# A change to a kernel

A Trainium2 kernel in raw Bass. Each change is traced through the code before it is run; then its result is given, and at the end why.

## The inputs

From the reference program:

~~~python
D_MODEL = 1024
BATCH = 1
SEQ = 256
DEPTH = 1
SSD_EXPAND = 2
D_INNER = SSD_EXPAND * D_MODEL
SSD_HEAD_DIM = 64
SSD_HEADS = D_INNER // SSD_HEAD_DIM
SSD_GROUPS = 8
SSD_STATE = 128
SSD_CONV = 5
SSD_CHUNK = 128
CONV_DIM = D_INNER + 2 * SSD_GROUPS * SSD_STATE
ATTN_HEAD_DIM = 64
ATTN_Q_HEADS = D_MODEL // ATTN_HEAD_DIM
ATTN_KV_HEADS = 4
ATTN_WIDTH = ATTN_Q_HEADS * ATTN_HEAD_DIM
KV_WIDTH = ATTN_KV_HEADS * ATTN_HEAD_DIM
WINDOW = 128
BLOCK = 128
N_BUCKETS = 32
MAX_DISTANCE = 128
D_FF = 4 * D_MODEL
EPS = 1e-6
IN_SPLITS = (D_INNER, CONV_DIM, 2 * SSD_HEADS, ATTN_WIDTH, KV_WIDTH, KV_WIDTH, 2 * D_MODEL)
N_IN = sum(IN_SPLITS)
GRID_W = 64
N_HEADS = 8
HEAD_DIM = 64
ATTN_WIDTH_2 = N_HEADS * HEAD_DIM
CONV_WIDTH = D_MODEL // 2
CONV_K = 3
WIN_ROWS_MAX = 8
WIN_COLS = 16
Q_COL_BLOCK = 16
KEY_COL_SPAN = 32
D_FF_2 = 4 * D_MODEL
NEG_INF = -1e30
PROJ_SPLITS = [ATTN_WIDTH_2, ATTN_WIDTH_2, ATTN_WIDTH_2, CONV_WIDTH, CONV_WIDTH, CONV_WIDTH, D_MODEL]
def setup_inputs(seed=0):
    out = dict(first_inputs(seed))
    for name, value in second_inputs(seed + 1).items():
        if name != "x":
            out[name + "_2"] = value
    return out
def setup_inputs(seed=0):
    import zlib
    import numpy as np
    out = dict(_drawn_inputs(seed))
    spreads = {}
    factors = {'attn_sink': 8.0,
     'norm1_g_2': 4.884,
     'q_norm_g_2': 64.0,
     'k_norm_g_2': 64.0,
     'norm2_g_2': 35.408,
     'rpb_2': 8.0}
    for name, (base, spread) in spreads.items():
        noise = np.random.default_rng([zlib.crc32(name.encode()), seed]).standard_normal(out[name].shape)
        drawn = base * np.exp(spread * noise) if base else spread * noise
        out[name] = __import__('jax').numpy.asarray(drawn.astype(out[name].dtype))
    for name, factor in factors.items():
        out[name] = (out[name] * factor).astype(out[name].dtype)
    return out
~~~

## The kernel

This version passes the check below. Parts that the changes do not touch are left out, as marked.

~~~python
import math
from contextlib import ExitStack
import concourse.bass as bass
from concourse import mybir
F32 = mybir.dt.float32
F32R = mybir.dt.float32r
I32 = mybir.dt.int32
ALU = mybir.AluOpType
ACT = mybir.ActivationFunctionType
AX_X = mybir.AxisListType.X
P = 128
TOK = 256
RT = TOK // P
D = 1024
# ... lines 15 to 20 left out
GW = D_INNER // GROUPS
# ... lines 22 to 34 left out
GRID_W = 64
XROW2 = TOK + 2
RAW_RING = 3
SPLIT_RING = 3
AHEAD = 2
PIECE = 2048
# ... lines 41 to 48 left out
S_WO = 51
S_MI = 55
S_MO = 71
S_Q2 = 87
# ... lines 53 to 60 left out
S_WO2 = 111
S_MI2 = 115
S_MO2 = 131
SLOTS = 147
# ... lines 65 to 85 left out
    for name, first, form, count in STRETCHES:
# ... lines 87 to 96 left out
def build(nc, w_stream, w_dt, x_in, params_in, table_in, onehot_in, gate_bias_in, post_in, rpb_in,
          rel_scratch, out):
    slots = slot_table()
    ctx = ExitStack()
    with ctx:
        base = (nc.sbuf_base + 31) // 32 * 32
        def at(name, shape, offset, dt=F32):
            return nc.alloc_sbuf_tensor_at(name, shape, dt, offset=base + offset)
# ... lines 105 to 110 stand in the diff
            return params[:, first:first + width]
        ident = param("ident")
        flip = param("flip")
        tri = param("tri").rearrange("p (m k) -> p m k", m=4)
        gain = param("gain").rearrange("p (n k) -> p n k", n=4)
# ... lines 116 to 135 left out
        ssq = scratch("ssq", [P, 4])
        root = scratch("root", [P, 2])
        rstd = scratch("rstd", [P, 2])
        row_scale = scratch("row_scale", [P, 3, 2])
# ... lines 140 to 145 left out
        ht_hi = at("ht_hi", [P, 8, TOK], 83968, F32R)
        ht_lo = at("ht_lo", [P, 8, TOK], 92160, F32R)
# ... lines 148 to 150 left out
        g_post = at("g_post", [P, 2, D], 108544)
# ... lines 152 to 186 left out
        x_state = at("x_state", [P, 2, GW], 210784)
        yt_hi = at("yt_hi", [P, 16, TOK], 116736, F32R)
        yt_lo = at("yt_lo", [P, 16, TOK], 133120, F32R)
        ff_hi = at("ff_hi", [P, 32, TOK], 116736, F32R)
# ... lines 191 to 196 stand in the diff
        cb2 = at("cb2", [P, 4, TOK], 137216)
        cc2 = at("cc2", [P, 4, TOK], 141312)
        acc2 = at("acc2", [P, 4, TOK], 145408)
        z2 = at("z2", [P, 4, XROW2], 149504)
# ... lines 201 to 210 left out
        ps = ctx.enter_context(nc.psum_tensor("ps", [P, 8, 512], F32))
        def sem(name):
            return ctx.enter_context(nc.semaphore(name))
        landed = [sem(f"piece_landed{i}") for i in range(RAW_RING)]
        hi_ready, lo_ready, piece_done = sem("hi_ready"), sem("lo_ready"), sem("piece_done")
# ... lines 216 to 223 left out
        ssq_ready, meansq_ready, root_ready = sem("ssq_ready"), sem("meansq_ready"), sem("root_ready")
        hn_ready, turned_hi, x_ready = sem("hn_ready"), sem("turned_hi"), sem("x_ready")
# ... lines 226 to 239 left out
        square_ready, ff_hi_ready, ff_ready = (
# ... lines 241 to 248 left out
        uses, fills, where = [0] * 8, [0] * 8, {}
        def ready(eng, key):
            eng.wait_ge(*where[key][2])
        def emptied(eng, key):
            eng.wait_ge(drained[where[key][0]], where[key][1] + 1)
        def drain_of(key):
            return drained[where[key][0]], 1
        def bank(key):
            return where[key][0]
        block = ctx.enter_context(nc.Block())
        @block.tensor
        def _(pe):
            def claim(key, b):
                if uses[b]:
                    pe.wait_ge(drained[b], uses[b])
                where[key] = [b, uses[b], None]
                uses[b] += 1
            def fill_of(key):
                b = where[key][0]
                fills[b] += 1
                where[key][2] = (filled[b], fills[b])
                return filled[b], 1
            def three(o, act_hi, act_lo, hi, lo, weights_still, first, last):
                pairs = ([(hi, act_hi), (hi, act_lo), (lo, act_hi)] if weights_still
                         else [(act_hi, hi), (act_hi, lo), (act_lo, hi)])
                for n, (still, moving) in enumerate(pairs):
                    ins = pe.matmul(o, still, moving, start=first and n == 0, stop=last and n == 2,
                                    skip_group_check=True)
                return ins
# ... lines 278 to 285 stand in the diff
                hi, lo = w_hi[s % SPLIT_RING], w_lo[s % SPLIT_RING]
                turned_first, key = hi_first[name]
                bank0 = 2 * pair[0]
                if opens:
                    claim((name, chunk, 0), bank0), claim((name, chunk, 1), bank0 + 1)
                if form == "tok":
                    regions = [(h, True, ps[:, bank0 + h, :], slice(h * P, h * P + P), slice(0, 512))
# ... lines 293 to 296 left out
                def product(o, act, w, kt, tokens, cols, first, last):
                    k, c = 4 * part + kt, slice(kt * 512 + cols.start, kt * 512 + cols.stop)
                    a, b = act[:, k, tokens], w[:, c]
                    return pe.matmul(o, a if form == "tok" else b, b if form == "tok" else a, start=first, stop=last,
                                     skip_group_check=True)
                for kt in range(4):
                    if kt % 2 == 0:
                        pe.wait_ge(turned_hi, turned_first + 2 * part + kt // 2 + 1)
                    for h, lead, o, tokens, cols in regions:
                        product(o, ht_hi, hi, kt, tokens, cols, opens and lead and kt == 0, False)
                        product(o, ht_hi, lo, kt, tokens, cols, False, False)
                emptied(pe, (key, 2 * part)), emptied(pe, (key, 2 * part + 1))
                for h, lead, o, tokens, cols in regions:
                    for kt in range(4):
                        ins = product(o, ht_lo, hi, kt, tokens, cols, False, closes and kt == 3)
                    if closes and h == 0 and (form == "tok" or not lead):
                        ins.then_inc(*fill_of((name, chunk, 0)))
                ins.then_inc(piece_done, 1)
# ... lines 315 to 320 stand in the diff
                pe.wait_ge(lo_ready, s + 1)
                if name in hi_first and chunk == 0 and form != "acc":
                    stream_hi_first(s)
                    return
                if form == "acc":
                    a_hi, a_lo = gathered[name]
                    tiles = [(n, r) for r in range(RT) for n in range(2)] if closes else \
                        [(n, r) for n in range(2) for r in range(RT)]
                    if name in hi_first and part == 0:
# ... lines 330 to 332 left out
                        pe.wait_ge(turned_hi, turned_first + 1)
                        for n, r in tiles:
                            for kt in range(2):
                                cols = slice(kt * 1024 + n * 512, kt * 1024 + n * 512 + 512)
# ... lines 337 to 340 left out
                        for n, r in tiles:
                            for kt in range(2):
                                cols = slice(kt * 1024 + n * 512, kt * 1024 + n * 512 + 512)
                                ins = pe.matmul(ps[:, 2 * n + r, :], a_lo[:, kt, r * P:r * P + P], hi[:, cols],
                                                start=False, stop=False, skip_group_check=True)
                        ins.then_inc(piece_done, 1)
                        return
                    for n, r in tiles:
# ... lines 349 to 351 left out
                        for kt in range(2):
                            k = 2 * part + kt
                            cols = slice(kt * 1024 + n * 512, kt * 1024 + n * 512 + 512)
# ... lines 355 to 363 left out
                if form == "dt":
                    b = 2 * pair[0]
                    claim("dt", b)
                    for k in range(8):
                        cols = slice(k * 64, k * 64 + 64)
# ... lines 369 to 405 left out
            def turn_pairs(name, source, count, first=0):
                for j in range(first, first + count):
# ... lines 408 to 415 left out
                    ins.then_inc(*fill_of(key))
            def turn_rows(name, source, part_ready):
                for r in range(RT):
                    for j in range(4):
# ... lines 420 to 423 left out
                        for i in range(2):
                            f = (2 * j + i) * P
                            ins = pe.transpose(ps[:, 4 + j, i * TOK + r * P:i * TOK + r * P + P],
                                               source[:, r, f:f + P], ident)
                        if r:
                            ins.then_inc(*fill_of(key))
            def norm_turn(j):
# ... lines 431 to 441 stand in the diff
                        pe.wait_ge(mixed_ready, 4 * j + 2 * r + q // 2 + 1)
                turn_rows(f"mix{j}", gates if j == 0 else gates2, part_ready)
            def scores(name, a, q_tile, k_tile):
                r = a // (4 if name == "a1" else 2)
                claim((name + "s", a, 0), 4)
                claim((name + "s", a, 1), 5)
                for h in range(2):
                    for e in range(2):
# ... lines 450 to 453 left out
                        if h:
                            ins.then_inc(*fill_of((name + "s", a, e)))
            def prob_turn(name, a, half, logit):
# ... lines 457 to 465 left out
                ins.then_inc(*fill_of(key))
# ... lines 467 to 532 left out
            def cumulate():
                claim("cum", 5)
                pe.wait_ge(adt_wide_ready, 1)
                for u in range(4):
                    pe.matmul(ps[:, 5, u * P:u * P + P], adt_wide[:, u].rearrange("p q h -> p (q h)"),
                              tri[:, u % 2], start=True, stop=False)
                    ins = pe.matmul(ps[:, 5, u * P:u * P + P], ndt_wide[:, u].rearrange("p q h -> p (q h)"),
                                    ident, start=False, stop=True)
                ins.then_inc(*fill_of("cum"))
            def ssd_cb(g):
# ... lines 543 to 546 left out
                ins.then_inc(*fill_of(("cb", g)))
            def ssd_across(g):
# ... lines 549 to 553 left out
                ins.then_inc(*fill_of(("off", g)))
            def ssd_between(s):
# ... lines 556 to 562 left out
            norm_turn(0)
            for s in range(SLOTS):
                name, form, chunk, part, opens, closes = slots[s]
                if name == "ao" and opens:
                    emptied(pe, ("a1o", 7))
# ... lines 568 to 583 stand in the diff
                    pe.wait_ge(row_one, 1)
                    claim("rel", 4)
                    pe.matmul(ps[0:Q_HEADS, 4, :], table[:, :], onehot[:, :], start=True,
                              stop=True).then_inc(*fill_of("rel"))
# ... lines 588 to 595 left out
                if s == S_DT + 1:
# ... lines 597 to 601 left out
                    ins.then_inc(*fill_of("dt_turn"))
# ... lines 603 to 620 left out
                    for j in range(2 * (s - 36), 2 * (s - 36) + 2):
                        pe.wait_ge(y_normed, j + 1)
                        turn_pairs("yt", xtok, 1, j)
                if s == S_WO - 1:
# ... lines 625 to 632 stand in the diff
                    for r in range(RT):
                        ins = pe.transpose(ps[:, 4, r * P:r * P + P], scale_wide[:, r, :], ident)
                    ins.then_inc(*fill_of("scale"))
                if s == 92:
# ... lines 637 to 662 left out
        def _(sp):
# ... lines 664 to 666 left out
            for s in range(SLOTS):
                if s >= RAW_RING:
                    sp.wait_ge(lo_ready, s - RAW_RING + 1)
                if s == S_DT:
                    sp.dma_start(raw[s % RAW_RING][:, 0:512], w_dt).then_inc(landed[s % RAW_RING], 16)
                else:
                    sp.dma_start(raw[s % RAW_RING][:, :], w_stream[piece_of[s]]).then_inc(
# ... lines 674 to 682 left out
        def width(s):
            return 512 if s == S_DT else PIECE
        @block.scalar
        def _(act):
            chain = [0]
            def link(ins):
                chain[0] += 1
                ins.then_inc(act_chain, 1)
# ... lines 691 to 699 stand in the diff
                    if j == 0:
                        act.wait_ge(x_landed[r], 16)
                        junk_out = x[:, r, :]
                    else:
                        junk_out = hn[:, r, :]
                    act.activation(junk_out, source[:, r, :], ACT.Square,
                                   accum_out=ssq[:, r:r + 1]).then_inc(ssq_ready, 1)
            def take_root(count, rows=slice(0, RT)):
                act.wait_ge(meansq_ready, count)
                act.activation(root[:, rows], rstd[:, rows], ACT.Sqrt).then_inc(root_ready, 1)
            turned = [0]
            def turned_hi_gain(name, j, dest, column):
                ready(act, (name, j))
                for i in range(2):
                    ins = act.activation(dest[:, 2 * j + i, :],
                                         ps[:, bank((name, j)), i * TOK:i * TOK + TOK],
                                         ACT.Copy, scale=column(2 * j + i))
                ins.then_inc(turned_hi, 1)
            def mix_hi(j):
                for q in range(4):
                    ready(act, (f"mix{j}", q))
# ... lines 721 to 734 stand in the diff
                for h in range(4):
                    ins = act.activation(logit[k][:, h, :], logit[k][:, h, :], ACT.Exp,
                                         bias=soft[:, k, 1, h:h + 1], accum_out=soft[:, k, 3, h:h + 1])
                if sink:
                    ins = act.activation(soft[:, k, 4, :], soft[:, k, 2, :], ACT.Exp)
                ins.then_inc(exp_ready, 1)
            def decay_exps(g, c):
                for d, dest in enumerate((decay[g % 2][c], decay_back[c])):
# ... lines 743 to 748 left out
                    act.activation(dest[:, :, :], ps[:, 5 + d, :].rearrange("p (h l) -> p h l", h=PER_GROUP),
                                   ACT.Exp).then_inc(*drain_of(key))
            def values_hi(a):
                r, tile = a // 4, 2 * (a % 4)
                ready(act, ("a1o", a))
                act.activation(ot_hi[:, tile:tile + 2, r * P:r * P + P],
                               ps[:, 7, 0:2 * P].rearrange("p (h i) -> p h i", h=2),
                               ACT.Copy).then_inc(ot_hi_ready, 1)
            def prob_out(name, a, half, prob_t):
                key = (name + "p", a, half)
                ready(act, key)
                act.activation(prob_t[a % 2][:, :, 2 * half:2 * half + 2, :],
                               ps[:, 6 + half, :].rearrange("p (j h i) -> p j h i", j=2, h=2),
                               ACT.Copy).then_inc(*drain_of(key))
            def feed_forward(name, c):
                first = 8 * (name == "mi2") + c
                for half in range(2):
                    key = (name, c, half)
                    ready(act, key)
                    if c or name == "mi2":
                        act.wait_ge(ff_ready, 2 * first - 1 + half)
                    act.activation(ff_tmp[half][:, :], ps[:, bank(key), :], ACT.Relu).then_inc(*drain_of(key))
                for half in range(2):
                    act.wait_ge(square_ready, 2 * first + half + 1)
                    act.activation(ff_hi[:, 4 * c + 2 * half:4 * c + 2 * half + 2, :],
                                   ff_tmp[half][:, :].rearrange("p (a b) -> p a b", a=2),
                                   ACT.Copy).then_inc(ff_hi_ready, 1)
            norm(0, x_first)
            take_root(1)
            split_hi(0)
            act.wait_ge(first_params_landed, 16)
            for j in range(4):
# ... lines 781 to 788 stand in the diff
                    act.activation(rel_row[:, :], ps[0:Q_HEADS, 4, :], ACT.Copy).then_inc(*drain_of("rel"))
                if s == 1:
                    act.wait_ge(params_landed, 16)
                    act.activation(a_pos[:, :], param("a_log"), ACT.Exp).then_inc(a_ready, 1)
                if name == "q" and closes:
                    for half in range(2):
                        ready(act, ("q", chunk, half))
                        f = 4 * chunk + 2 * half
                        act.activation(q_t[:, f:f + 2, ::-1],
                                       ps[:, bank(("q", chunk, half)), :].rearrange("p (a b) -> p a b", a=2),
                                       ACT.Copy).then_inc(*drain_of(("q", chunk, half)))
                if name == "kv" and closes:
                    for half, dest in enumerate((k_t, v_tok)):
                        ready(act, ("kv", 0, half))
                        act.activation(dest[:, :, :],
                                       ps[:, bank(("kv", 0, half)), :].rearrange("p (a b) -> p a b", a=2),
                                       ACT.Copy).then_inc(*drain_of(("kv", 0, half)))
# ... lines 806 to 831 left out
                if name == "xbc" and closes:
# ... lines 833 to 848 left out
                    for i in range(4):
# ... lines 850 to 852 left out
                        act.activation(conv_acc[k][:, i, :], conv_in[k][:, i, PAD:PAD + TOK], ACT.Identity,
                                       scale=conv_w[:, 2, f:f + 1], bias=conv_b[:, f:f + 1]).then_inc(conv_tap0, 1)
# ... lines 855 to 861 left out
                if 0 <= s - 28 < GROUPS:
                    g = s - 28
                    act.wait_ge(gated, g + 1)
                    for c in range(RT):
                        if g or c:
                            act.wait_ge(gsq_ready, 2 * g + c)
                        act.activation(junk[:, :], xtok[:, c, g * GW:g * GW + GW], ACT.Square,
                                       accum_out=gstat[:, 0, 2 * g + c:2 * g + c + 1]).then_inc(gsq_ready, 1)
                if 0 <= s - 26 < GROUPS:
# ... lines 871 to 875 left out
                    act.activation(cb[:, :, :], ps[:, 7, 0:2 * P].rearrange("p (c l) -> p c l", c=2),
                                   ACT.Copy).then_inc(*drain_of(key))
                    decay_exps(g, 0)
                    decay_exps(g, 1)
                if 0 <= s - 27 < GROUPS:
                    key = ("state", s - 27)
                    ready(act, key)
                    act.activation(state[:, :, :], ps[:, 7, :].rearrange("p (a b) -> p a b", a=2),
                                   ACT.Copy).then_inc(*drain_of(key))
                if name == "z" and closes:
                    for r in range(RT):
                        key = ("z", chunk, r)
                        ready(act, key)
                        act.activation(zg[:, r, chunk * 512:chunk * 512 + 512], ps[:, bank(key), :],
                                       ACT.Silu).then_inc(*drain_of(key))
                if s == 35:
                    act.wait_ge(gmean_ready, 1)
                    act.activation(gstat[:, 2, :], gstat[:, 1, :], ACT.Sqrt).then_inc(groot_ready, 1)
# ... lines 894 to 898 left out
                if 36 <= s < 40:
                    for j in range(2 * (s - 36), 2 * (s - 36) + 2):
                        turned_hi_gain("yt", j, yt_hi, lambda f: ssd_gain[:, f:f + 1])
# ... lines 902 to 908 stand in the diff
                    norm(1, x)
                    take_root(4)
# ... lines 911 to 919 stand in the diff
                if name in ("q2", "k2") and closes:
                    part_of = 0 if name == "q2" else 1
                    if part_of == 0:
                        act.wait_ge(scale_ready, 2)
                    for r in range(RT):
                        key = (name, 0, r)
                        scale = row_scale[:, 0, r:r + 1]
# ... lines 927 to 931 left out
                        act.activation(ff_tmp[0][:, :], ps[:, bank(key), :],
                                       ACT.Square, scale=scale).then_inc(*drain_of(key))
                if s == S_K2 + 1:
                    act.wait_ge(hmean_ready, 1)
                    act.activation(hstat[:, 2, :], hstat[:, 1, :], ACT.Sqrt).then_inc(hroot_ready, 1)
                if name == "v2" and closes:
                    for r in range(RT):
                        ready(act, ("v2", 0, r))
                        act.activation(v2[:, r, :], ps[:, bank(("v2", 0, r)), :],
                                       ACT.Copy, scale=row_scale[:, 0, r:r + 1]).then_inc(*drain_of(("v2", 0, r)))
                if s == 93:
                    for j in range(4):
                        key = ("qk", j)
                        ready(act, key)
                        act.activation(qk2_t[:, 2 * j:2 * j + 2, ::-1 if j < 2 else 1],
                                       ps[:, bank(key), :].rearrange("p (a b) -> p a b", a=2),
                                       ACT.Copy, scale=qk_gain[:, j // 2:j // 2 + 1]).then_inc(*drain_of(key))
                if 0 <= s - 95 < 4:
                    exps(s - 95, logit2, 8, False)
                if 0 <= s - 97 < 4:
# ... lines 952 to 954 left out
                    act.activation(o2_hi[:, 2 * g:2 * g + 2, r * P:r * P + P],
                                   ps[:, 7, 0:2 * P].rearrange("p (h i) -> p h i", h=2),
                                   ACT.Copy).then_inc(ot_hi_ready, 1)
# ... lines 958 to 960 left out
                if s == S_CH2 + 2:
                    emptied(act, ("ch2", 0, 0)), emptied(act, ("ch2", 0, 1))
                    for i in range(4):
                        act.activation(acc2[:, i, :], z2[:, i, 1:1 + TOK], ACT.Copy,
                                       scale=conv_w2[:, 1, i:i + 1]).then_inc(tap2_ready, 1)
                if s == S_CH2 + 4:
                    act.wait_ge(conv2_ready, 1)
                    act.activation(co_hi[:, :, :], acc2[:, :, :], ACT.Copy).then_inc(co_hi_ready, 1)
                if name == "g2" and closes:
                    for r in range(RT):
# ... lines 971 to 975 left out
                        act.activation(gates2[:, r, chunk * 512:chunk * 512 + 512], ps[:, bank(key), :],
                                       ACT.Sigmoid, scale=row_scale[:, 0, r:r + 1]).then_inc(*drain_of(key))
                if s == S_WO2 - 1:
                    mix_hi(1)
# ... lines 980 to 985 stand in the diff
        @block.vector
        def _(dve):
            chain = [0]
            def link(ins):
                chain[0] += 1
                ins.then_inc(dve_chain, 1)
# ... lines 992 to 999 stand in the diff
            squares, roots, highs = [0], [0], [0]
            def root_of(wait_squares):
                squares[0] += wait_squares
                dve.wait_ge(ssq_ready, squares[0])
                mean(D, rstd[:, :], ssq[:, 0:2]).then_inc(meansq_ready, 1)
                roots[0] += 1
                dve.wait_ge(root_ready, roots[0])
                link(dve.reciprocal(rstd[:, :], root[:, :]))
# ... lines 1008 to 1018 left out
            def turned_lo_gain(name, j, hi, lo, column):
                highs[0] += 1
                dve.wait_ge(turned_hi, highs[0])
                for i in range(2):
                    f = 2 * j + i
                    ins = dve.scalar_tensor_tensor(lo[:, f, :], ps[:, bank((name, j)), i * TOK:i * TOK + TOK],
                                                   column(f), hi[:, f, :].bitcast(F32),
                                                   ALU.mult, ALU.subtract)
                ins.then_inc(*drain_of((name, j)))
            def mix_lo(j):
                for q in range(4):
                    highs[0] += 1
                    dve.wait_ge(turned_hi, highs[0])
                    key = (f"mix{j}", q)
                    dve.tensor_tensor(ht_lo[:, 2 * q:2 * q + 2, :],
# ... lines 1034 to 1063 stand in the diff
                        cols = slice(n * 512, n * 512 + 512)
                        ready(dve, (name, n, r))
                        if name == "mo2":
                            ins = dve.scalar_tensor_tensor(x[:, r, cols], ps[:, 2 * n + r, :],
                                                           row_scale[:, 1, r:r + 1], x[:, r, cols],
                                                           ALU.mult, ALU.add)
                        else:
                            ins = dve.tensor_tensor(x[:, r, cols], ps[:, 2 * n + r, :], x[:, r, cols], ALU.add)
                        ins.then_inc(*drain_of((name, n, r)))
            def softmax_max(name, a, logit, bias, sink):
# ... lines 1074 to 1076 left out
                for half in range(2):
                    key = (name + "s", a, half)
                    ready(dve, key)
                    dve.scalar_tensor_tensor(logit[k][:, 2 * half:2 * half + 2, :],
                                             ps[:, 4 + half, :].rearrange("p (h j) -> p h j", h=2),
                                             HD ** -0.5, bias(half), ALU.mult,
                                             ALU.add).then_inc(*drain_of(key))
# ... lines 1084 to 1179 left out
            def ssd_gate(g):
                cols = slice(g * GW, g * GW + GW)
# ... lines 1182 to 1215 left out
            def feed_forward(name, c):
# ... lines 1217 to 1221 left out
                for half in range(2):
                    dve.wait_ge(ff_hi_ready, 2 * first + half + 1)
                    f = 4 * c + 2 * half
                    dve.tensor_tensor(ff_lo[:, f:f + 2, :], ff_tmp[half][:, :].rearrange("p (a b) -> p a b", a=2),
                                      ff_hi[:, f:f + 2, :].bitcast(F32), ALU.subtract).then_inc(ff_ready, 1)
            def mix(j, dest, first, second):
                for r in range(RT):
                    for n in range(2):
# ... lines 1230 to 1234 left out
                        dve.tensor_tensor(own, ps[:, 2 * n + r, :], own, ALU.mult).then_inc(*drain_of(key))
                        emptied(dve, key)
                        emptied(dve, (first, n, r))
                        dve.tensor_tensor(a, a, b, ALU.add).then_inc(mixed_ready, 1)
            def gate_first(name, dest, half):
                for n in range(2):
                    for r in range(RT):
                        ready(dve, (name, n, r))
                        v = dest[:, r, half * D + n * 512:half * D + n * 512 + 512]
                        dve.tensor_tensor(v, ps[:, 2 * n + r, :], v, ALU.mult).then_inc(*drain_of((name, n, r)))
            norm_first(x_first)
            split_lo(0)
            dve.wait_ge(first_params_landed, 16)
            for j in range(4):
# ... lines 1249 to 1257 stand in the diff
                    dve.tensor_scalar(neg_sink[:, :], param("sink"), -1.0, None, ALU.mult)
                if s == S_DT:
                    ready(dve, "dt")
                    dve.tensor_copy(dt_feat[0:64, :], ps[0:64, bank("dt"), 0:TOK]).then_inc(*drain_of("dt"))
                if s == S_DT + 1:
# ... lines 1263 to 1266 left out
                    ins.then_inc(*drain_of("dt_turn"))
# ... lines 1268 to 1275 left out
                if s >= 11 and (s - 11) % 2 == 0 and (s - 11) // 2 < 6:
# ... lines 1277 to 1280 left out
                    dve.tensor_copy(dest, ps[:, 5, :]).then_inc(*drain_of(("turn", c, 1)))
# ... lines 1282 to 1317 left out
                if name == "gate" and closes:
# ... lines 1319 to 1322 left out
                    for r in range(RT):
# ... lines 1324 to 1326 left out
                        dve.tensor_tensor(v, ps[:, bank(key), :], v, ALU.add).then_inc(*drain_of(key))
                if s == 35:
                    dve.wait_ge(gsq_ready, 16)
                    mean(GW, gstat[:, 1, :], gstat[:, 0, :]).then_inc(gmean_ready, 1)
# ... lines 1331 to 1337 left out
                if 36 <= s < 40:
                    for j in range(2 * (s - 36), 2 * (s - 36) + 2):
                        turned_lo_gain("yt", j, yt_hi, yt_lo, lambda f: ssd_gain[:, f:f + 1])
                if s == S_SO - 1:
                    dve.wait_ge(gate_ready, 1)
                    gate_first("ao", gates, 1)
                if s == S_WO - 1:
                    mix(0, gates, "ao", "so")
# ... lines 1346 to 1352 stand in the diff
                    norm_scale()
# ... lines 1354 to 1362 stand in the diff
                    dve.wait_ge(scale_ready, 2)
                    dve.tensor_copy(scale_wide[:, :, :], row_scale[:, 0, :].unsqueeze(2).to_broadcast([P, RT, P])
                                    ).then_inc(wide_ready, 1)
                if s == S_Q2 + 1:
                    ready(dve, "scale")
                    dve.tensor_copy(scale_row[:, 0, :], ps[:, 4, 0:TOK]).then_inc(*drain_of("scale"))
                    emptied(dve, "scale")
                    link(dve.tensor_tensor(scale_row[:, 1, :], scale_row[:, 0, :], scale_row[:, 0, :], ALU.mult))
                if name in ("cb2", "cc2") and closes:
                    dest, power = (cb2, 0) if name == "cb2" else (cc2, 1)
                    for half in range(2):
                        key = (name, 0, half)
                        ready(dve, key)
                        dve.tensor_tensor(dest[:, 2 * half:2 * half + 2, :],
                                          ps[:, bank(key), :].rearrange("p (a b) -> p a b", a=2),
                                          scale_row[:, power, :].unsqueeze(1).to_broadcast([P, 2, TOK]),
                                          ALU.mult).then_inc(*drain_of(key))
                if name in ("q2", "k2") and closes:
                    part_of = 0 if name == "q2" else 1
                    for r in range(RT):
                        emptied(dve, (name, 0, r))
                        o = (2 * part_of + r) * HEADS2
                        dve.tensor_reduce(hstat[:, 0, o:o + HEADS2],
                                          ff_tmp[0][:, :].rearrange("p (h d) -> p h d", h=HEADS2), AX_X,
                                          ALU.add).then_inc(hsum_ready, 1)
                if s == S_K2 + 1:
                    dve.wait_ge(hsum_ready, 4)
                    mean(HD, hstat[:, 1, :], hstat[:, 0, :]).then_inc(hmean_ready, 1)
# ... lines 1391 to 1457 left out
        def _(pool):
            chain = [0]
            def link(ins):
                chain[0] += 1
                ins.then_inc(pool_chain, 1)
                pool.wait_ge(pool_chain, chain[0])
# ... lines 1464 to 1530 left out
            count = 0
# ... lines 1532 to 1547 left out
def packed(inputs):
# ... lines 1549 to 1571 left out
    stream = np.concatenate(parts)
# ... lines 1573 to 1578 left out
    at = np.arange(P)
# ... lines 1580 to 1582 left out
    cols = np.arange(GRID_W)[None, :]
# ... lines 1584 to 1628 left out
~~~

## The check

Each version is built for the chip and then run in the instruction-level simulator with its race detector on. The run must end, and the outputs must be finite and agree with the reference within bounds. A version can fail by a data race, a semaphore race, a deadlock, NaN or inf, wrong values, a read of memory that it has not written, or a refusal by the build. The simulator fills memory that was never written with NaN and refuses most reads of bytes that still belong to an earlier tile.

## Change 1, to the kernel above

~~~diff
--- before.py
+++ after.py
@@ -105,6 +105,10 @@
         raw = [at(f"raw{i}", [P, PIECE], 8192 * i) for i in range(RAW_RING)]
         w_hi = [at(f"w_hi{i}", [P, PIECE], 24576 + 8192 * i, F32R) for i in range(SPLIT_RING)]
         w_lo = [at(f"w_lo{i}", [P, PIECE], 49152 + 8192 * i, F32R) for i in range(SPLIT_RING)]
+        q2_hi = at("q2_hi", [P, PIECE], 124928, F32R)
+        q2_lo = at("q2_lo", [P, PIECE], 157696, F32R)
+        def split_home(s):
+            return (q2_hi, q2_lo) if s == S_Q2 + 1 else (w_hi[s % SPLIT_RING], w_lo[s % SPLIT_RING])
         params = at("params", [P, PARAM_COLS], 73728)
         def param(name):
             first, width = PARAM_AT[name]
@@ -191,6 +195,7 @@
         ff_lo = at("ff_lo", [P, 32, TOK], 149504, F32R)
         hn = at("hn", [P, RT, D], 198656)
         ff_tmp = [at(f"ff_tmp{i}", [P, 512], 206848 + 2048 * i) for i in range(2)]
+        square_out = [at(f"square_out{i}", [P, 512], 206848 + 2048 * i) for i in range(2)]
         qk2 = at("qk2", [P, RT, 1024], 116736)
         v2 = at("v2", [P, RT, 512], 124928)
         qk2_t = at("qk2_t", [P, 8, TOK], 129024)
@@ -278,8 +283,9 @@
             gathered = {"ao": (ot_hi, ot_lo), "so": (yt_hi, yt_lo), "wo": (ht_hi, ht_lo),
                         "mo": (ff_hi, ff_lo), "ab2": (o2_hi, o2_lo), "cv2": (co_hi, co_lo),
                         "wo2": (ht_hi, ht_lo), "mo2": (ff_hi, ff_lo)}
-            hi_first = {"q": (0, "norm0"), "wo": (12, "mix0"), "mi": (16, "norm1"), "q2": (20, "norm2"),
+            hi_first = {"q": (0, "norm0"), "wo": (12, "mix0"), "mi": (16, "norm1"),
                         "wo2": (24, "mix1"), "mi2": (28, "norm3")}
+            crossed = ("wo", "mo", "wo2", "mo2")
             pair = [0]
             def stream_hi_first(s):
                 name, form, chunk, part, opens, closes = slots[s]
@@ -315,6 +321,56 @@
                 if closes:
                     where[(name, chunk, 1)][2] = (piece_done, s + 1)
                     pair[0] ^= 1
+            def stream_crossed(s, between=None):
+                name, part = slots[s][0], slots[s][3]
+                a_hi, a_lo = gathered[name]
+                pe.wait_ge(lo_ready, s + 2)
+                for r in range(RT):
+                    for n in range(2):
+                        b = 2 * n + r
+                        for t in range(2):
+                            hi, lo = split_home(s + t)
+                            if between and (r, n, t) == (1, 1, 1):
+                                between()
+                            for kt in range(2):
+                                k = 2 * (part + t) + kt
+                                cols = slice(kt * 1024 + n * 512, kt * 1024 + n * 512 + 512)
+                                ins = three(ps[:, b, :], a_hi[:, k, r * P:r * P + P],
+                                            a_lo[:, k, r * P:r * P + P], hi[:, cols], lo[:, cols],
+                                            False, False, t == 1 and kt == 1)
+                            if b == 3:
+                                ins.then_inc(piece_done, 1)
+                        if b < 3:
+                            ins.then_inc(*fill_of((name, n, r)))
+                where[(name, 1, 1)][2] = (piece_done, s + 2)
+            def stream_q2(s):
+                bank0 = 2 * pair[0]
+                first_turned = 20
+                for r in range(RT):
+                    claim(("q2", 0, r), bank0 + r)
+                    tokens = slice(r * P, r * P + P)
+                    for part in range(2):
+                        pe.wait_ge(lo_ready, s + part + 1)
+                        hi, lo = split_home(s + part)
+                        pe.wait_ge(turned_hi, first_turned + 2 * r + part + 1)
+                        for kt in range(4):
+                            for m, w in enumerate((hi, lo)):
+                                pe.matmul(ps[:, bank0 + r, :], ht_hi[:, 4 * part + kt, tokens],
+                                          w[:, kt * 512:kt * 512 + 512], start=part == 0 and kt == 0 and m == 0,
+                                          stop=False, skip_group_check=True)
+                        if r == 0 and part == 1:
+                            norm2_turn(1)
+                        emptied(pe, ("norm2", r, part))
+                        for kt in range(4):
+                            ins = pe.matmul(ps[:, bank0 + r, :], ht_lo[:, 4 * part + kt, tokens],
+                                            hi[:, kt * 512:kt * 512 + 512], start=False, stop=part == 1 and kt == 3,
+                                            skip_group_check=True)
+                        if r:
+                            ins.then_inc(piece_done, 1)
+                    if r == 0:
+                        ins.then_inc(*fill_of(("q2", 0, 0)))
+                where[("q2", 0, 1)][2] = (piece_done, s + 2)
+                pair[0] ^= 1
             def stream(s, between=None):
                 name, form, chunk, part, opens, closes = slots[s]
                 hi, lo = w_hi[s % SPLIT_RING], w_lo[s % SPLIT_RING]
@@ -431,11 +487,21 @@
                 def part_ready(r, q):
                     if j == 0 and q == 0:
                         pe.wait_ge(hn_ready, r + 1)
-                    if j in (1, 2) and q % 2 == 0:
-                        pe.wait_ge(x_ready, 4 * j - 4 + 2 * r + q // 2 + 1)
+                    if j == 1:
+                        pe.wait_ge(x_ready, 4 * r + q + 1)
                     if j == 3 and q % 2 == 0:
                         emptied(pe, ("wo2", q // 2, r))
                 turn_rows(f"norm{j}", x_first if j == 0 else x, part_ready)
+            def norm2_turn(r):
+                for k in range(2):
+                    key = ("norm2", r, k)
+                    claim(key, 4 + 2 * r + k)
+                    for i in range(4):
+                        if i % 2 == 0:
+                            pe.wait_ge(x_ready, 8 + 4 * r + 2 * k + i // 2 + 1)
+                        f = (4 * k + i) * P
+                        ins = pe.transpose(ps[:, 4 + 2 * r + k, i * P:i * P + P], x[:, r, f:f + P], ident)
+                    ins.then_inc(*fill_of(key))
             def mix_turn(j):
                 def part_ready(r, q):
                     if q % 2 == 0:
@@ -568,16 +634,21 @@
                 if name == "so":
                     emptied(pe, ("yt", part))
                 if name == "wo" and part:
-                    emptied(pe, ("mix0", part))
+                    emptied(pe, ("mix0", part + (part == 2)))
                 if name == "wo2" and part:
-                    emptied(pe, ("mix1", part))
+                    emptied(pe, ("mix1", part + (part == 2)))
                 if name in ("mo", "mo2"):
-                    pe.wait_ge(ff_ready, part + 1 + (16 if name == "mo2" else 0))
+                    pe.wait_ge(ff_ready, part + 1 + (part == 14) + (16 if name == "mo2" else 0))
                 if name == "ab2" and opens:
                     emptied(pe, ("a2o", 3))
                 if name == "cv2" and opens:
                     pe.wait_ge(co_ready, 1)
-                stream(s, ssd_between)
+                if s == S_Q2:
+                    stream_q2(s)
+                elif name in crossed and s + 1 < SLOTS and slots[s + 1][0] == name and slots[s + 1][5]:
+                    stream_crossed(s, (lambda: norm2_turn(0)) if name == "mo" else None)
+                elif s != S_Q2 + 1 and not (name in crossed and closes):
+                    stream(s, ssd_between)
                 if s == 0:
                     pe.wait_ge(params_landed, 16)
                     pe.wait_ge(rel_landed, 32)
@@ -625,8 +696,6 @@
                     mix_turn(0)
                 if s == S_MI - 1:
                     norm_turn(1)
-                if s == S_Q2 - 1:
-                    norm_turn(2)
                 if s == S_Q2 + 1:
                     pe.wait_ge(wide_ready, 1)
                     claim("scale", 4)
@@ -691,9 +760,11 @@
                 act.wait_ge(act_chain, chain[0])
             def split_hi(s):
                 act.wait_ge(landed[s % RAW_RING], 16 * (s // RAW_RING + 1))
-                if s >= SPLIT_RING:
+                if s == S_Q2 + 1:
+                    act.wait_ge(piece_done, S_MO + 8)
+                elif s >= SPLIT_RING:
                     act.wait_ge(piece_done, s - SPLIT_RING + 1)
-                act.activation(w_hi[s % SPLIT_RING][:, 0:width(s)], raw[s % RAW_RING][:, 0:width(s)],
+                act.activation(split_home(s)[0][:, 0:width(s)], raw[s % RAW_RING][:, 0:width(s)],
                                ACT.Copy).then_inc(hi_ready, 1)
             def norm(j, source):
                 for r in range(RT):
@@ -721,14 +792,23 @@
                     act.activation(ht_hi[:, 2 * q:2 * q + 2, :],
                                    ps[:, bank((f"mix{j}", q)), :].rearrange("p (a b) -> p a b", a=2),
                                    ACT.Copy).then_inc(turned_hi, 1)
-            def post_squares(name, count):
-                act.preload_act_table(ACT.Sqrt)
-                for r in range(RT):
-                    for n in range(2):
-                        ready(act, (name, n, r))
-                        act.activation(hn[:, r, n * 512:n * 512 + 512], ps[:, 2 * n + r, :], ACT.Square,
-                                       accum_out=ssq[:, 2 * n + r:2 * n + r + 1]).then_inc(ssq_ready, 1)
-                    take_root(count + r, slice(r, r + 1))
+            def post_squares(name, r, squared, count):
+                for n in range(2):
+                    ready(act, (name, n, r))
+                    if r:
+                        act.wait_ge(ssq_ready, squared + n + 1)
+                    act.activation(square_out[n][:, :], ps[:, 2 * n + r, :], ACT.Square,
+                                   accum_out=ssq[:, 2 * n + r:2 * n + r + 1]).then_inc(ssq_ready, 1)
+                take_root(count + r, slice(r, r + 1))
+            def norm2_hi(r):
+                for k in range(2):
+                    ready(act, ("norm2", r, k))
+                    for i in range(4):
+                        f = 4 * k + i
+                        ins = act.activation(ht_hi[:, f, r * P:r * P + P],
+                                             ps[:, bank(("norm2", r, k)), i * P:i * P + P],
+                                             ACT.Copy, scale=gain[:, 2, f:f + 1])
+                    ins.then_inc(turned_hi, 1)
             def exps(a, logit, first, sink):
                 act.wait_ge(negmax_ready, first + a + 1)
                 k = a % 2
@@ -781,8 +861,11 @@
                 turned_hi_gain("norm0", j, ht_hi, lambda f: gain[:, 0, f:f + 1])
             split_hi(1)
             for s in range(SLOTS):
-                if s + AHEAD < SLOTS:
+                late = s in (S_MI - 1, S_MI2 - 1)
+                if s + AHEAD < SLOTS and s != S_Q2 - 1 and not late:
                     split_hi(s + AHEAD)
+                if s == S_Q2 - 2:
+                    split_hi(S_Q2 + 1)
                 name, form, chunk, part, opens, closes = slots[s]
                 if s == 0:
                     ready(act, "rel")
@@ -902,7 +985,9 @@
                 if s == S_WO - 1:
                     mix_hi(0)
                 if s == S_MI - 1:
-                    post_squares("wo", 2)
+                    act.preload_act_table(ACT.Sqrt)
+                    for r in range(RT):
+                        post_squares("wo", r, 2, 2)
                     for j in range(4):
                         turned_hi_gain("norm1", j, ht_hi, lambda f: gain[:, 1, f:f + 1])
                 if s == S_MI:
@@ -911,9 +996,10 @@
                 if name in ("mi", "mi2") and closes:
                     feed_forward(name, chunk)
                 if s == S_Q2 - 1:
-                    post_squares("mo", 5)
-                    for j in range(4):
-                        turned_hi_gain("norm2", j, ht_hi, lambda f: gain[:, 2, f:f + 1])
+                    act.preload_act_table(ACT.Sqrt)
+                    for r in range(RT):
+                        post_squares("mo", r, 8, 5)
+                        norm2_hi(r)
                 if s == S_Q2:
                     norm(2, x)
                     take_root(7)
@@ -980,6 +1066,8 @@
                 if s == S_MI2 - 1:
                     for j in range(4):
                         turned_hi_gain("norm3", j, ht_hi, lambda f: gain[:, 3, f:f + 1])
+                if late:
+                    split_hi(s + AHEAD)
                 if s == S_MI2:
                     norm(3, x)
                     take_root(8)
@@ -992,8 +1080,8 @@
                 dve.wait_ge(dve_chain, chain[0])
             def split_lo(s):
                 dve.wait_ge(hi_ready, s + 1)
-                dve.tensor_tensor(w_lo[s % SPLIT_RING][:, 0:width(s)], raw[s % RAW_RING][:, 0:width(s)],
-                                  w_hi[s % SPLIT_RING][:, 0:width(s)].bitcast(F32),
+                hi, lo = split_home(s)
+                dve.tensor_tensor(lo[:, 0:width(s)], raw[s % RAW_RING][:, 0:width(s)], hi[:, 0:width(s)].bitcast(F32),
                                   ALU.subtract).then_inc(lo_ready, 1)
             def mean(size, out, sums_in):
                 return dve.tensor_scalar(out, sums_in, 1.0 / size, EPS, ALU.mult, ALU.add)
@@ -1034,30 +1122,41 @@
                                       ps[:, bank(key), :].rearrange("p (a b) -> p a b", a=2),
                                       ht_hi[:, 2 * q:2 * q + 2, :].bitcast(F32),
                                       ALU.subtract).then_inc(*drain_of(key))
-            def post_norm(name, which):
-                for r in range(RT):
-                    row = slice(r, r + 1)
-                    for n in range(2):
-                        squares[0] += 1
-                        dve.wait_ge(ssq_ready, squares[0])
-                        if n:
-                            link(dve.tensor_tensor(ssq[:, row], ssq[:, row], ssq[:, 2 + r:3 + r], ALU.add))
-                            if name == "mo":
-                                link(dve.tensor_tensor(ssq[:, row], ssq[:, row], row_scale[:, 2, row], ALU.mult))
-                            mean(D, rstd[:, row], ssq[:, row]).then_inc(meansq_ready, 1)
-                        cols = slice(n * 512, n * 512 + 512)
-                        dve.tensor_tensor(hn[:, r, cols], ps[:, 2 * n + r, :], g_post[:, which, cols],
-                                          ALU.mult).then_inc(*drain_of((name, n, r)))
-                    roots[0] += 1
-                    dve.wait_ge(root_ready, roots[0])
-                    link(dve.reciprocal(rstd[:, row], root[:, row]))
-                    if name == "mo":
-                        link(dve.tensor_tensor(rstd[:, row], rstd[:, row], row_scale[:, 1, row], ALU.mult))
-                    for n in range(2):
-                        cols = slice(n * 512, n * 512 + 512)
-                        emptied(dve, (name, n, r))
-                        dve.scalar_tensor_tensor(x[:, r, cols], hn[:, r, cols], rstd[:, row],
-                                                 x[:, r, cols], ALU.mult, ALU.add).then_inc(x_ready, 1)
+            def post_norm(name, which, r):
+                row = slice(r, r + 1)
+                for n in range(2):
+                    cols = slice(n * 512, n * 512 + 512)
+                    squares[0] += 1
+                    dve.wait_ge(ssq_ready, squares[0])
+                    if n:
+                        link(dve.tensor_tensor(ssq[:, row], ssq[:, row], ssq[:, 2 + r:3 + r], ALU.add))
+                        if name == "mo":
+                            link(dve.tensor_tensor(ssq[:, row], ssq[:, row], row_scale[:, 2, row], ALU.mult))
+                        mean(D, rstd[:, row], ssq[:, row]).then_inc(meansq_ready, 1)
+                    dve.tensor_tensor(hn[:, r, cols], ps[:, 2 * n + r, :], g_post[:, which, cols],
+                                      ALU.mult).then_inc(*drain_of((name, n, r)))
+                roots[0] += 1
+                dve.wait_ge(root_ready, roots[0])
+                link(dve.reciprocal(rstd[:, row], root[:, row]))
+                if name == "mo":
+                    link(dve.tensor_tensor(rstd[:, row], rstd[:, row], row_scale[:, 1, row], ALU.mult))
+                for n in range(4):
+                    cols = slice(n * 256, n * 256 + 256)
+                    emptied(dve, (name, n // 2, r))
+                    dve.scalar_tensor_tensor(x[:, r, cols], hn[:, r, cols], rstd[:, row],
+                                             x[:, r, cols], ALU.mult, ALU.add).then_inc(x_ready, 1)
+            def norm2_lo(r):
+                for k in range(2):
+                    highs[0] += 1
+                    dve.wait_ge(turned_hi, highs[0])
+                    key = ("norm2", r, k)
+                    for i in range(4):
+                        f = 4 * k + i
+                        ins = dve.scalar_tensor_tensor(ht_lo[:, f, r * P:r * P + P],
+                                                       ps[:, bank(key), i * P:i * P + P], gain[:, 2, f:f + 1],
+                                                       ht_hi[:, f, r * P:r * P + P].bitcast(F32),
+                                                       ALU.mult, ALU.subtract)
+                    ins.then_inc(*drain_of(key))
             def add_residual(name):
                 for r in range(RT):
                     for n in range(2):
@@ -1249,9 +1348,11 @@
                 turned_lo_gain("norm0", j, ht_hi, ht_lo, lambda f: gain[:, 0, f:f + 1])
             split_lo(1)
             for s in range(SLOTS):
-                late = s in (S_WO - 1, S_MI - 1, S_Q2 - 1, S_WO2 - 1, S_MI2 - 1)
-                if s + AHEAD < SLOTS and not late:
+                late = s in (S_WO - 1, S_MI - 1, S_WO2 - 1, S_MI2 - 1)
+                if s + AHEAD < SLOTS and s != S_Q2 - 1 and not late:
                     split_lo(s + AHEAD)
+                if s == S_Q2 - 2:
+                    split_lo(S_Q2 + 1)
                 name, form, chunk, part, opens, closes = slots[s]
                 if s == 0:
                     dve.wait_ge(params_landed, 16)
@@ -1346,7 +1447,8 @@
                     mix_lo(0)
                 if s == S_MI - 1:
                     dve.wait_ge(post_landed, 48)
-                    post_norm("wo", 0)
+                    for r in range(RT):
+                        post_norm("wo", 0, r)
                     for j in range(4):
                         turned_lo_gain("norm1", j, ht_hi, ht_lo, lambda f: gain[:, 1, f:f + 1])
                 if s == S_MI:
@@ -1354,9 +1456,9 @@
                 if name in ("mi", "mi2") and closes:
                     feed_forward(name, chunk)
                 if s == S_Q2 - 1:
-                    post_norm("mo", 1)
-                    for j in range(4):
-                        turned_lo_gain("norm2", j, ht_hi, ht_lo, lambda f: gain[:, 2, f:f + 1])
+                    for r in range(RT):
+                        post_norm("mo", 1, r)
+                        norm2_lo(r)
                 if s == S_Q2:
                     norm_scale()
                 if s == S_Q2:
~~~

### Trace

1. The hunks in order.
- New `q2_hi` (124928) and `q2_lo` (157696), 8192 bytes per partition each; `split_home(s)` picks them for slot 88.
- `square_out`, on the bytes of `ff_tmp`.
- PE: `q2` leaves `hi_first`; `stream_crossed` serves the last two pieces of wo, mo, wo2, mo2; `stream_q2` serves slots 87 and 88; `norm2_turn` uses banks 4 to 7; `x_ready` counts change; three part waits change; `norm_turn(2)` goes.
- ACT: `split_hi` wait for slot 88, `post_squares` per row tile, `norm2_hi`, slot order.
- DVE: `split_lo`, `post_norm` per row tile with four `x_ready` increments, `norm2_lo`, slot order.

2. Bytes of the new homes. `ff_hi` is 116736 to 149504, 1024 bytes per k. `q2_hi`, 124928 to 133120, is k 8 to 15; `q2_lo`, 157696 to 165888, is k 8 to 15 of `ff_lo`. mo reads `k = 2 * part + kt`, so these are parts 4 to 7, slots 75 to 78. Does the split overwrite a live operand? `act.wait_ge(piece_done, S_MO + 8)` is 79, met when slots 0 to 78 are finished. DVE writes `q2_lo` after `hi_ready` 89, which follows that wait. Earlier `ff_hi` and `ff_lo` writes reach PE through `ff_ready`, so they are ordered too.

3. Later owners of those bytes. `qk2` ends at 116736 + 8192 = 124928, just below, so its r=0 write may overlap q2's r=1 matmuls. `v2` (124928) and `qk2_t` (129024) are written after the v2 and qk fills, behind q2 on PE. `cb2` to `z2` end at 153632, below `q2_lo`, and start above `q2_hi`. The homes of `scale_wide`, `scale_row` and the tensors of lines 201 to 210 are left out, as are Pool's transfers, so an overlap with `q2_lo` there cannot be tested.

4. Split order, ACT and DVE. At s=85 both engines split 87, then 88; at s=86 neither splits; at s=87 comes 89. The sequence is unbroken, so `hi_ready` and `lo_ready` keep their meaning. Slot 87 uses `w_hi[0]`, last held by 84, and waits `piece_done` 85; slot 84 is an ordinary part 13, finished before the crossed pair. Slot 89 waits 87, meeting buffer 2 of slot 86. Slot 90 waits 88, buffer 0 of slot 87. Slot 91 waits 89, buffer 1 of slot 85. Raw 88 needs `lo_ready` 86, and 85 was split at s=83.

5. `stream_crossed` at wo: slots 53 and 54, triggered at part 2. `lo_ready` must reach 55; the DVE splits 54 at s=52, after piece 51 frees buffer 0. Is that blocked by the PE? Piece 51 is an ordinary part 0, so no. Tiles go r=0: banks 0, 2; r=1: banks 1, 3. `k = 2 * (part + t) + kt` gives 4 to 7. `piece_done` rises only on bank 3, once at t=0, the last read of slot 53, and once at t=1, making 55. `where[(name, 1, 1)][2] = (piece_done, s + 2)` agrees. The replaced waits: `mix0` 3 at part 2; `ff_ready` 14+1+1 = 16 at mo part 14. Both cover the second piece. mo2 triggers at slot 145, and 146 < 147.

6. Late splits. At s=54 ACT does the wo squares first and then `split_hi(56)`, needing `piece_done` 54, already met by slot 53. PE's slot 55 was split at s=53. s=114 has the same shape. No wait of the wo squares needs slot 56.

7. mo with `between`. PE stands before bank 3's t=1 and waits `x_ready` 9 to 12. Can those arrive? ACT at s=86 needs banks 0 and 2, filled in r=0; to reach s=86 it needs `piece_done` 85 and 79, both past. It squares r=0; DVE forms the mean, ACT the root, and DVE adds four quarters to x: 8 earlier from wo plus 4 = 12. No step needs bank 3. `norm2_turn(0)` claims 4 and 5, last drained by norm1. Then bank 3 finishes and `piece_done` becomes 87. ACT's `norm2_hi(0)` precedes the r=1 squares, and DVE's `norm2_lo(0)` precedes `post_norm` r=1, so their order agrees.

8. x counts. Quarter n is 256 columns. `norm2_turn` waits 8 + 4r + 2k + i//2 + 1 for columns 512k + 128i: r=1, k=1, i=2 gives 16, the last. norm1 waits 4r + q + 1 for its 256 columns, last 8. Each update waits `emptied(dve, (name, n // 2, r))`, which is the completed `hn` write.

9. `stream_q2`. `turned_hi` before it: norm0 4, yt 8, mix0 4, norm1 4 = 20. `norm2_hi` adds 21 to 24 in order (r, k), and the wait is 20 + 2r + part + 1. r=0 claims an even bank, 0 or 2, drained by `post_norm` r=0; r=1 claims its odd neighbour, drained by r=1. `norm2_turn(1)` needs x from r=1, whose squares need bank 1's fill and `piece_done` 87, both past. Before the `ht_lo` matmuls, `emptied(pe, ("norm2", r, part))` follows `norm2_lo`'s last increment. `piece_done` goes to 88 after r=1 part 0, the last reader of slot 87, then 89. The start flag is true once per bank. `pair` still toggles.

10. Do the `ht_hi` writes meet old readers? The mi matmuls of norm1 precede norm2's transposes on PE, and the Trainium skill's tensor page says matmuls complete in program order; ACT waits for that fill. Banks 4 to 7 pass from PE to ACT by the fill and to DVE by `turned_hi`, so no two engines share one at once, the collision the PSUM page warns of. Later `claim("scale", 4)` waits for `norm2_lo`'s drain.

11. `square_out`. wo: r=1 waits `ssq_ready` 2 + n + 1 = 3, 4, the r=0 write of the same buffer; norm0 gave 2, wo ends at 6, norm1 at 8, so mo's `squared` 8 fits. Are ff_tmp's readers finished at mo? ACT's fill wait follows PE's `ff_ready` 16. The next `ff_tmp` writes, mi c=0 and q2, come after `take_root` for r=1, which needs DVE's wait on every square. `meansq_ready` runs 2, 3, 4, 5, 6, 7 as `take_root` asks.

12. `hn`. ACT no longer writes it in `post_squares`. DVE writes each half before reading it. norm1's junk write is ordered by `ssq_ready` 8, and norm2's follows fills that required `x_ready` 16.

13. Operands: PSUM with one SBUF tensor and a per-partition gain on DVE, a PSUM read with an SBUF scale on ACT, fp32 transposes of 128 columns. DVE takes one PSUM input, as the PSUM page requires, and outputs fit the bank.

14. Weighing. Every printed wait can be met, and every reuse found is ordered. The riskiest new access is the write of `q2_hi` over mo operands in use, closed by `act.wait_ge(piece_done, S_MO + 8)`. What remains is an unseen tensor or Pool transfer in the bytes of `q2_lo` during slots 87 and 88, which would be a data race. The forecast is a pass.

Verdict before the run: it passes the check (chance of passing: 75 in 100).

### Result

The version passed the check. It also gave the right result on a Trainium2 chip.

## Why change 1 passed

A near version failed with a data race:

~~~text
PsumBankConflict: PSUM bank conflict (core 0): Activation READ(ps) and the earlier DVE READ(ps) both use PSUM bank 0, partitions 0-31, and nothing orders them: the earlier instruction is DVE instruction #469 and engine Activation is only synchronized with DVE instructions through #467.
Prior Instruction I-8913 : DVE TensorTensor wait:S[bank_filled0]>=12 out=[dt.float32@hn_130_set:[[2048, 128], [1, 512]]] in=[dt.float32@ps_set:[[4096, 128], [1, 512]], dt.float32@g_post_80_set:[[2048, 128], [1, 512]]] op=AluOpType.mult  update:S[bank_drained0]++1
[cut]
~~~

From that version to this one:

~~~diff
--- before.py
+++ after.py
@@ -1127,13 +1127,13 @@
                 for n in range(2):
                     cols = slice(n * 512, n * 512 + 512)
-                    ready(dve, (name, n, r))
+                    squares[0] += 1
+                    dve.wait_ge(ssq_ready, squares[0])
+                    if n:
+                        link(dve.tensor_tensor(ssq[:, row], ssq[:, row], ssq[:, 2 + r:3 + r], ALU.add))
+                        if name == "mo":
+                            link(dve.tensor_tensor(ssq[:, row], ssq[:, row], row_scale[:, 2, row], ALU.mult))
+                        mean(D, rstd[:, row], ssq[:, row]).then_inc(meansq_ready, 1)
                     dve.tensor_tensor(hn[:, r, cols], ps[:, 2 * n + r, :], g_post[:, which, cols],
                                       ALU.mult).then_inc(*drain_of((name, n, r)))
-                squares[0] += 2
-                dve.wait_ge(ssq_ready, squares[0])
-                link(dve.tensor_tensor(ssq[:, row], ssq[:, row], ssq[:, 2 + r:3 + r], ALU.add))
-                if name == "mo":
-                    link(dve.tensor_tensor(ssq[:, row], ssq[:, row], row_scale[:, 2, row], ALU.mult))
-                mean(D, rstd[:, row], ssq[:, row]).then_inc(meansq_ready, 1)
                 roots[0] += 1
                 dve.wait_ge(root_ready, roots[0])
~~~

The place closest to breaking is `post_norm`, where ACT and DVE both read the same product bank `ps[:, 2 * n + r, :]`. ACT squares it and then increments `ssq_ready`; DVE multiplies it by `g_post` into `hn`. In the passing version DVE runs `squares[0] += 1` and `dve.wait_ge(ssq_ready, squares[0])` before each multiply, so ACT's read of that bank has completed first.

The near version had `ready(dve, (name, n, r))` there and waited for both squares only after both multiplies. That wait orders DVE behind the PE fill alone, which ACT's square also waits for. The message shows this: the DVE multiply into `hn` carries only `wait:S[bank_filled0]>=12`, and "nothing orders" it against Activation's read of bank 0. The Activation instruction is cut from the message; it is likely the square in `post_squares`.

The rule is on the PSUM skill page: two engines on one bank and quadrant at once collide, reads against reads included, and the hardware does not arbitrate. Message and page agree. No chip run of the near version is shown.

The kernel before the change also had `dve.wait_ge(ssq_ready, squares[0])` before the multiply, in its own `post_norm`.

The trace in hindsight. The forecast was right. No step settles the deciding pair. Step 7 traces the squares, mean, root and additions to x without the `hn` multiply; step 12 checks `hn` but not the bank it is computed from.

Step 10 is true but too narrow: "Banks 4 to 7 pass from PE to ACT by the fill and to DVE by `turned_hi`, so no two engines share one at once" holds for those banks, but the risk lay in banks 0 to 3, which it leaves out; step 14's "every reuse found is ordered" inherits the gap.

The recounted numbers hold: 79, 55, 16, `x_ready` 16, `turned_hi` 20, `piece_done` 89.

Steps 3 and 14 rested on left-out lines about `q2_lo`; the pass settles that doubt for the simulator's race detector.

To carry over. When a change reorders two engines that both read one PSUM bank, check that a semaphore orders the two reads themselves, since waiting on the same matmul fill does not and the PSUM skill page counts read against read as a collision.
